# A change to a kernel

A Trainium2 kernel in raw Bass. Each change is traced through the code before it is run; then its result is given, and at the end why.

## The inputs

From the reference program:

~~~python
D_MODEL = 2048
BATCH = 1
SEQ = 256
DEPTH = 1
MIX_WIDTH = D_MODEL
DIFF_WIDTH = MIX_WIDTH // 2
MLA_WIDTH = MIX_WIDTH - DIFF_WIDTH
DH_DIFF = 64
DV_DIFF = 2 * DH_DIFF
H_DIFF = DIFF_WIDTH // DV_DIFF
QK_NOPE = 128
QK_ROPE = 64
QK_HEAD = QK_NOPE + QK_ROPE
V_MLA = 128
H_MLA = MLA_WIDTH // V_MLA
Q_LORA = 512
KV_LORA = 256
ROPE_THETA = 10000.0
D_FF = ((8 * D_MODEL + 3 * 256 - 1) // (3 * 256)) * 256
REL_BUCKETS = 32
REL_MAX_DIST = 128
Q_BLOCK = 128
EPS = 1e-6
Q_DIFF_COLS = H_DIFF * 2 * DH_DIFF
K_DIFF_COLS = H_DIFF * 2 * DH_DIFF
V_DIFF_COLS = H_DIFF * DV_DIFF
IN_COLS = Q_DIFF_COLS + K_DIFF_COLS + V_DIFF_COLS + Q_LORA + KV_LORA + QK_ROPE
N_MEM = 256
BRANCH_W = 1024
N_BRANCH = 3
CHUNK = 128
SG_GROUPS = 8
SG_GROUP_W = BRANCH_W // SG_GROUPS
SSM_GROUP_W = 16
SSM_GROUPS = BRANCH_W // SSM_GROUP_W
SSM_STATE = 64
XA_HEADS = 4
XA_HEAD_DIM = BRANCH_W // XA_HEADS
N_IN = 7 * BRANCH_W + N_BRANCH * D_MODEL
DT_MIN = 1e-3
DT_MAX = 1e-1
EIG_CLIP = 1e-4
def setup_inputs(seed=0):
    out = dict(first_inputs(seed))
    for name, value in second_inputs(seed + 1).items():
        if name != "x":
            out[name + "_2"] = value
    return out
def setup_inputs(seed=0):
    import zlib
    import numpy as np
    out = dict(_drawn_inputs(seed))
    spreads = {}
    factors = {'g_norm1': 8.0,
     'g_q_diff': 8.0,
     'g_k_diff': 8.0,
     'lambda_vecs': 8.0,
     'g_subln': 23.774,
     'g_q_a': 8.0,
     'g_kv_a': 8.0,
     'g_q_mla': 8.0,
     'g_k_mla': 8.0,
     'g_norm2': 7.068,
     'mem_norm_g_2': 41.711,
     'sg_ln_g_2': 42.456,
     'sg_ln_b_2': 64.0,
     'ssm_a_re_2': 64.0,
     'ssm_a_im_2': 26.352,
     'ssm_log_dt_2': 27.616,
     'ssm_b_re_2': 35.032,
     'ssm_b_im_2': 37.008,
     'ssm_c_re_2': 36.416,
     'ssm_c_im_2': 37.72,
     'glu_w_2': 27.0,
     'glu_b_2': 64.0,
     'pre_norm_g_2': 4.963,
     'post_norm_g_2': 8.0,
     'sg_w_2': 2.723,
     'sg_b_2': 8.0,
     'ssm_d_2': 8.0}
    for name, (base, spread) in spreads.items():
        noise = np.random.default_rng([zlib.crc32(name.encode()), seed]).standard_normal(out[name].shape)
        drawn = base * np.exp(spread * noise) if base else spread * noise
        out[name] = __import__('jax').numpy.asarray(drawn.astype(out[name].dtype))
    for name, factor in factors.items():
        out[name] = (out[name] * factor).astype(out[name].dtype)
    return out
~~~

## The kernel

This version passes the check below. Parts that the changes do not touch are left out, as marked.

~~~python
from contextlib import ExitStack, contextmanager
import numpy as np
import concourse.bass as bass
from concourse import mybir
F32 = mybir.dt.float32
F32R = mybir.dt.float32r
ALU = mybir.AluOpType
ACT = mybir.ActivationFunctionType
AXX = mybir.AxisListType.X
P = 128
SEQ = 256
TT = SEQ // P
D = 2048
KD = D // P
W = 512
# ... lines 16 to 21 left out
SLOTS = 4
# ... lines 23 to 62 left out
XG_END, BR0_END, BR2_END, GLU_END, F_END, OUT_END = 112, 160, 208, 216, 264, 296
# ... lines 64 to 71 left out
class Place:
    SERIES = ("raw", "ring", "fold", "unit", "block", "chunk", "ada", "head", "norm", "tanh", "high", "link")
    def __init__(self, engine, name, link):
        self.engine, self.name, self.sem = engine, name, link
        self.n = dict.fromkeys(self.SERIES, 0)
        self.i, self.per = None, {}
    def at(self, series, ahead=0):
        v = self.n[series] + ahead
        return v if self.i is None or not self.per.get(series) else self.i * self.per[series] + v
    def step(self, series, k=1):
        self.n[series] += k
    def slot(self, series, slots):
        assert self.i is None or self.per.get(series, 0) % slots == 0
        return self.n[series] % slots
# ... lines 86 to 90 left out
    def link(self, ins):
        ins.then_inc(self.sem, 1)
        self.step("link")
        self.engine.wait_ge(self.sem, self.at("link"))
# ... lines 95 to 98 left out
        before = dict(self.n)
# ... lines 100 to 108 left out
def build(nc, t, out):
    ctx = ExitStack()
    with ctx:
        def sb(name, shape, dt=F32, stack=ctx):
            return stack.enter_context(nc.sbuf_tensor(name, shape, dt))
        def sem(name):
            return ctx.enter_context(nc.semaphore(name))
        sb("front", [P, 96])
        raw = sb("raw", [P, SLOTS, 2, W])
        w_hi = sb("w_hi", [P, SLOTS, 2, W], F32R)
        w_lo = sb("w_lo", [P, SLOTS, 2, W], F32R)
        x_hi = sb("x_hi", [P, KD, SEQ], F32R)
        x_lo = sb("x_lo", [P, KD, SEQ], F32R)
# ... lines 122 to 125 left out
        gate_row = sb("gate_row", [P, D])
        b_gate = gate_row[:, :].rearrange("p (a n) -> p a n", a=TT)
# ... lines 128 to 133 left out
        mod_cols = sb("mod_cols", [P, 4, KD])
        comb = sb("comb", [P, 3, KD])
        c_act = sb("c_act", [P, 3, KD])
        neg_half = sb("neg_half", [P, 64])
        eps = sb("eps", [P, TT])
        stats = sb("stats", [P, 12, TT])
# ... lines 140 to 147 left out
        part_sums = sb("part_sums", [P, TT, 4])
# ... lines 149 to 155 left out
        with ExitStack() as ph:
            x_tok = sb("x_tok", [P, TT, D], stack=ph)
            m_tok = sb("m_tok", [P, TT, D], stack=ph)
            ring = sb("ring", [P, RING, AW], stack=ph)
            k_tok = sb("k_tok", [P, TT, BW], stack=ph)
            junk0 = sb("junk0", [P, D], stack=ph)
# ... lines 162 to 171 left out
        with ExitStack() as ph:
# ... lines 173 to 186 left out
            with ExitStack() as q:
                squares = sb("squares", [P, 2, D], stack=q)
            bias_t = sb("bias_t", [P, HD, TT, SEQ], stack=ph)
        scaled_mla = lg[:, :, 1, 0:2 * P].rearrange("p s (a n) -> p s a n", a=TT)
        with ExitStack() as ph:
            x1 = sb("x1", [P, TT, D], stack=ph)
            xn = sb("xn", [P, TT, D], stack=ph)
# ... lines 194 to 197 left out
        with ExitStack() as ph:
# ... lines 199 to 209 left out
            m_lo = sb("m_lo", [P, KD, SEQ], F32R, stack=ph)
# ... lines 211 to 221 left out
            out_t = sb("out_t", [P, TT, D], stack=ph)
# ... lines 223 to 225 left out
            with ExitStack() as q:
                m_hi = sb("m_hi", [P, KD, SEQ], F32R, stack=q)
            st = sb("st", [P, 2 * D], stack=ph)
            states = st[:, :].rearrange("p (b r j t) -> p b r j t", b=PHASE_BLOCKS, r=2, t=TAU)
        ln_rows = gate_row[:, :].rearrange("p (k n) -> p k n", k=2)
# ... lines 231 to 239 left out
        psum = ctx.enter_context(nc.psum_tensor("psum", [P, 8, W], F32))
        line_dram = nc.dram_tensor("rel_line", (HD, P, W), F32, kind="Internal").ap()
        x1_dram = nc.dram_tensor("x1_kept", (P, TT * D), F32, kind="Internal").ap()
        landed = [sem(f"landed{i}") for i in range(SLOTS)]
        ring_landed = [sem(f"ring_landed{i}") for i in range(RING)]
        ring_used = sem("ring_used")
        raw_used, hi_ready, units_multiplied = sem("raw_used"), sem("hi_ready"), sem("units_multiplied")
        pair_taken = [sem("pair0_taken"), sem("pair1_taken")]
# ... lines 248 to 251 left out
        norm_asked, norm_given = sem("norm_asked"), sem("norm_given")
        tanh_ready, tanh_used = sem("tanh_ready"), sem("tanh_used")
        act_link, dve_link, pool_link = sem("act_link"), sem("dve_link"), sem("pool_link")
# ... lines 255 to 269 left out
        ssm_in, sgw_in, sgw_masked, parts_set, ln_in, side_in, pe_in = (
            sem(n) for n in ("ssm_in", "sgw_in", "sgw_masked", "parts_set", "ln_in", "side_in", "pe_in"))
        v_copied, v_set, u_copied, z_taken, ya_set = (sem(n) for n in ("v_copied", "v_set", "u_copied", "z_taken", "ya_set"))
        bx_copied, bu_summed, bu_taken, states_set = (sem(n) for n in ("bx_copied", "bu_summed", "bu_taken", "states_set"))
        ssm_cols_set, phases_set, phases_used = (sem(n) for n in ("ssm_cols_set", "phases_set", "phases_used"))
        q_turned, x_max, x_exp, x_wT_set, x_done = (sem(n) for n in ("q_turned", "x_max", "x_exp", "x_wT_set", "x_done"))
        yb_high, yb_low, rs_set = sem("yb_high"), sem("yb_low"), sem("rs_set")
        y_summed, y_squared, y_poly, y_tanh, y_set = (sem("y_" + n) for n in ("summed", "squared", "poly", "tanh", "set"))
# ... lines 278 to 283 stand in the diff
            return x.rearrange("(a p) n -> p a n", p=P)
        def pair(p):
            return psum[:, 2 * p:2 * p + 2, :]
        block = ctx.enter_context(nc.Block())
        @block.sync
        def _(sp):
            pl = Place(sp, "sp", None)
# ... lines 291 to 297 left out
            def load(seg, src=None):
                for kind in seg:
                    k, c = pl.n["fold"] % KD, pl.n["fold"] // KD * AW
                    if kind == "b":
                        s = pl.slot("ring", RING)
# ... lines 303 to 307 left out
                    s = pl.slot("raw", SLOTS)
                    sp.wait_ge(raw_used, pl.at("raw", 1))
                    if kind == "a":
                        sp.dma_start(raw[:, s, :, :].rearrange("p a n -> p (a n)"),
                                     views["w_ada"][:, k, c:c + AW]).then_inc(landed[s], 16)
                        pl.step("fold")
                    else:
                        name, k, c, width = next(src)
                        sp.dma_start(raw[:, s, :, 0:width], views[name][:, k:k + 2, bass.ds(c, width)]).then_inc(landed[s], 16)
                    pl.step("raw")
            def first_weights():
                for name, c in (("xa_wk", 0), ("xa_wv", 0), ("xa_wk", W), ("xa_wv", W)):
                    for k in range(0, KD, 2):
                        yield name, k, c, W
                for b in IN_ORDER:
                    for k in range(0, KD, 2):
# ... lines 324 to 326 left out
            load("b" * KD)
# ... lines 328 to 349 left out
            with pl.loop("ffn", 2, raw=16) as i:
                load(S0 + S0, walk("w_gate", 0, (i + 4) * W, W))
                load(S0 + S0, walk("w_up", 0, (i + 4) * W, W))
            with pl.loop("down", 2, raw=24) as i:
                load("g" * 12, walk("w_down", 0, i * 2 * W, W))
                load("g" * 12, walk("w_down", 0, i * 2 * W + W, W))
            with pl.loop("ffn2", 5, raw=16) as i:
                load(S0 + S0, walk("w_gate", 0, (i + 6) * W, W))
                load(S0 + S0, walk("w_up", 0, (i + 6) * W, W))
            with pl.loop("down2", 2, raw=20) as i:
# ... lines 360 to 367 left out
            with pl.loop("branch2", 4, raw=12) as i:
                load(S0 + S0, walk("w_in_2", 0, i * W + (7 * BW + 2 * D), W))
# ... lines 370 to 372 left out
            with pl.loop("branch1", 4, raw=12) as i:
                load(S0 + S0, walk("w_in_2", 0, i * W + (7 * BW + D), W))
                load(S0, walk("w_branch", 8, i * W, W))
            with pl.loop("w_out_2", 2, raw=16) as i:
                load(S0 + S0, walk("w_out_2", 0, i * 2 * W, W))
                load(S0 + S0, walk("w_out_2", 0, i * 2 * W + W, W))
            for a in range(TT):
                for h in range(2):
                    sp.wait_ge(out_set, 2 * a + h + 1)
                    sp.dma_start(tok_view(out)[:, a, h * BW:(h + 1) * BW], out_t[:, a, h * BW:(h + 1) * BW]).then_inc(stored, 16)
            sp.wait_ge(stored, 16 * 2 * TT)
        @block.tensor
        def _(pe):
            pl = Place(pe, "pe", None)
            pe.sem_inc(units_multiplied, SLOTS)
            pe.sem_inc(raw_used, SLOTS)
            pe.sem_inc(ring_used, RING)
            pe.sem_inc(pair_taken[0], 1)
            pe.sem_inc(pair_taken[1], 1)
# ... lines 392 to 395 left out
            def turn(srcs, rows=P):
                bank = 4 + pl.slot("chunk", 2)
                pe.wait_ge(chunks_taken, pl.at("chunk", 1))
                for j, src in enumerate(srcs):
# ... lines 400 to 408 left out
            def banks_free():
                operand_ready()
                pe.wait_ge(pair_taken[0], (pl.n["block"] + 1) // 2 + 1)
                pe.wait_ge(pair_taken[1], pl.n["block"] // 2 + 1)
# ... lines 413 to 415 left out
            def multiply(seg):
                for kind in seg:
                    if kind != "g":
                        pl.step("fold")
                        pl.step("ring" if kind == "b" else "raw")
                        continue
                    pl.step("raw")
                    b, u, units, width = pl.slot("block", 2), state["u"], state["units"], state["width"]
                    if u == 0:
                        pe.wait_ge(pair_taken[b], pl.at("block", 0) // 2 + 1 if pl.i is None else taken_value(b))
                    pe.wait_ge(raw_used, pl.at("raw", SLOTS))
                    s = pl.slot("unit", SLOTS)
                    for a in range(TT):
                        for kk in range(2):
                            k = state["tile"] + 2 * u + kk
                            cut = slice(a * P, (a + 1) * P)
                            for n, (x, w) in enumerate(((state["hi"], w_hi), (state["lo"], w_hi), (state["hi"], w_lo))):
                                last = pe.matmul(pair(b)[:, a, 0:width], x[:, k, cut], w[:, s, kk, 0:width],
                                                 start=(u == 0 and kk == 0 and n == 0),
                                                 stop=(u == units - 1 and kk == 1 and n == 2))
                    last.then_inc(units_multiplied, 1)
                    pl.step("unit")
# ... lines 438 to 442 left out
            def sum_ada():
                g = pl.n["ada"]
                if g < BY_RING:
                    pe.wait_ge(ring_used, RING + KD * (g + 1))
                elif g in RING_AGAIN:
                    pe.wait_ge(ring_used, RING + KD * (g + 1 - RING_AGAIN[0] + BY_RING))
                else:
                    pe.wait_ge(raw_used, pl.at("raw", SLOTS))
# ... lines 451 to 546 left out
            def score_first():
                for s, bank in enumerate((0, 5)):
                    pe.wait_ge(head_taken, s + 1)
                    if s == 0:
                        pe.wait_ge(pair_taken[0], (pl.n["block"] + 1) // 2 + 1)
# ... lines 552 to 611 left out
            pe.wait_ge(pair_taken[0], (pl.n["block"] + 1) // 2 + 1)
# ... lines 613 to 615 left out
            pe.wait_ge(pair_taken[1], pl.n["block"] // 2 + 1)
# ... lines 617 to 729 left out
            first = pl.n["unit"] + DOWN2
# ... lines 731 to 742 left out
            def up_to(u):
                while pl.n["unit"] - first < u:
                    at = pl.n["unit"] - first
                    if at < 0:
                        if (at + DOWN2) % 10 == 0:
                            begin(f_hi, f_lo, 0, 10)
                    elif at >= F_END:
                        if (at - F_END) % 8 == 0:
                            begin(m_hi, m_lo, 0, 8)
                    elif at < XG_END:
                        if at % 8 == 0:
                            begin(x_hi, x_lo, 0, 8)
                    elif BR2_END <= at < GLU_END:
                        if at % 4 == 0:
                            begin(yb_hi, yb_lo, 0, 4)
                    else:
                        c = (at - (XG_END if at < BR2_END else GLU_END)) % 12
                        if c == 0:
                            begin(x_hi, x_lo, 0, 8)
                        elif c == 8:
                            begin(yo_hi, yo_lo, 0, 4)
                    multiply("g")
            def drive(i):
# ... lines 766 to 768 left out
                for ri in range(2):
                    for j in range(2):
                        q = i % 2 * 2 + j
                        rows = slice(32 * q, 32 * q + 32)
# ... lines 773 to 775 left out
            def read(k):
                pe.wait_ge(states_set, k + 1)
                to = tile(f"read{k}")
                for f in range(2):
                    for ri in range(2):
                        for q in range(4):
                            rows = slice(32 * q, 32 * q + 32)
# ... lines 783 to 948 left out
            up_to(F_END)
            pe.wait_ge(tile_free[0], TILE["m4"] // 2 + 1)
            pe.wait_ge(tile_free[1], TILE["m5"] // 2 + 1)
            for j in range(2):
                up_to(F_END + 4 + j)
                pe.wait_ge(merged_set, 12)
                turn_tokens("m", 6 + j, merged)
            for j in range(2):
# ... lines 957 to 963 stand in the diff
            act.dma_start(ident[:, :], t["ident"]).then_inc(c_in, 16)
            for name, source in WIDE_ROWS.items():
                at, n = ROWS[name]
                act.dma_start(v_rows[at:at + n, :], t[source].rearrange("(k n) -> k n", n=P)).then_inc(
                    c_in if name == "c" else wide_rows_in, 16)
            act.dma_start(b_rows[:, :], t["b_ada"].rearrange("(k n) -> k n", n=P)).then_inc(wide_rows_in, 16)
            act.dma_start(m_tok[:, :, :], tok_view(t["mem_2"])).then_inc(mem_in, 16)
            def split(seg, width=W):
                for kind in seg:
                    if kind == "g":
                        s, r = pl.slot("unit", SLOTS), pl.slot("raw", SLOTS)
                        act.wait_ge(landed[r], pl.landed())
                        act.wait_ge(units_multiplied, pl.at("unit", 1))
                        act.activation(w_hi[:, s, :, 0:width], raw[:, r, :, 0:width], ACT.Copy).then_inc(hi_ready, 1)
                        pl.step("unit")
                    pl.step("raw")
            def high(hi, scales=None, shifts=None, bank=None):
                c = pl.slot("chunk", 2)
# ... lines 982 to 999 left out
            def high_and_split(hi, kinds, scale=None, shift=None):
                for k in range(0, KD, 2):
# ... lines 1002 to 1005 left out
            def all_multiplied():
                act.wait_ge(units_multiplied, pl.at("unit", SLOTS))
            def copy_out(dst, beyond, width=W):
                p = pl.slot("block", 2)
                act.wait_ge(units_multiplied, pl.at("unit", SLOTS - beyond))
                act.activation(dst, pair(p)[:, :, 0:width], ACT.Copy).then_inc(pair_taken[p], 1)
# ... lines 1012 to 1015 left out
            def tanh_out(dst, beyond):
                p = pl.slot("block", 2)
                act.wait_ge(units_multiplied, pl.at("unit", SLOTS - beyond))
                act.wait_ge(tanh_used, pl.at("tanh", 1))
                act.activation(dst, pair(p), ACT.Tanh, scale=0.5).then_inc(tanh_ready, 1)
                pl.step("tanh")
            def mean_square(x, junk, slot):
                for a in range(TT):
                    last = act.activation(junk[a], x[:, a, :], ACT.Square, accum_out=stats[:, slot, a:a + 1])
                    if a == 0:
                        pl.link(last)
                last.then_inc(norm_asked, 1)
                pl.step("norm")
            act.wait_ge(chunks_taken, 2 + 1)
            act.activation(c_act[:, 0, :], col("c", 0, KD), ACT.Tanh, scale=0.5).then_inc(c_tanh, 1)
# ... lines 1031 to 1033 left out
            act.wait_ge(norm_given, 1)
            for a in range(TT):
                act.activation(m_tok[:, a, :], m_tok[:, a, :], ACT.Copy, scale=stats[:, 0, a:a + 1]).then_inc(mem_scaled, 1)
# ... lines 1037 to 1040 left out
            high_all(x_hi, KD, lambda k: col("mem_g", k))
            act.wait_ge(x_in, 16)
            act.wait_ge(norm_asked, 1)
# ... lines 1044 to 1047 left out
            act.wait_ge(norm_given, 2)
            for a in range(TT):
                act.activation(x_tok[:, a, :], x_tok[:, a, :], ACT.Copy, scale=stats[:, 1, a:a + 1]).then_inc(x_scaled, 1)
# ... lines 1051 to 1062 left out
            xa_end = pl.n["unit"] + SLOTS
            split("ggg")
            act.wait_ge(units_multiplied, xa_end)
            for k in range(0, KD, 2):
# ... lines 1067 to 1078 left out
            def evicted():
                act.wait_ge(pair_taken[0], taken_count(0))
                act.wait_ge(pair_taken[1], taken_count(1))
            def square_latent():
                for slot, lo, hi in ((3, 3072, 3584), (4, 3584, 3840)):
                    for a in range(TT):
                        last = act.activation(squares[:, a, 0:hi - lo], proj[:, a, lo:hi], ACT.Square, accum_out=stats[:, slot, a:a + 1])
                    last.then_inc(norm_asked, 1)
                    act.wait_ge(norm_asked, pl.at("norm", 1))
                    pl.step("norm")
            def square_heads(a):
                act.activation(squares[:, a, :], proj[:, a, 0:D], ACT.Square).then_inc(qk_squared, 1)
# ... lines 1091 to 1140 left out
            pl.step("norm", 4)
            all_multiplied()
            def square_out():
                for s in range(2):
                    take_weights(s, stT[:, s, 1, :], pl.at("head", s + 1))
                for s in range(2):
# ... lines 1147 to 1150 left out
                    last.then_inc(norm_asked, 1)
            def high_diff(i):
                for s in range(2):
                    act.wait_ge(head_oT, pl.at("head", s + 1))
                    pl.link(act.activation(turned[:, s, 0:SEQ], psum[:, 4 * s + 3, 256:512], ACT.Identity, scale=comb[:, 2, 0:1]))
                    act.activation(x_hi[:, i * 2 + s:i * 2 + s + 1, :], turned[:, s, 0:SEQ].unsqueeze(1), ACT.Copy).then_inc(head_high, 1)
# ... lines 1157 to 1172 left out
            def square_q(half):
                evicted()
                for a in range(TT):
                    cut = slice(half * 768, (half + 1) * 768)
                    act.activation(squares[:, a, cut], qm[:, a, cut], ACT.Square).then_inc(latent_squared, 1)
# ... lines 1178 to 1283 left out
            first = pl.n["unit"] + DOWN2
            def up_to(u):
                split("g" * (first + u + LEAD - pl.n["unit"]))
# ... lines 1287 to 1297 left out
            def copy_to(dst, ready, b):
                p = pl.slot("block", 2)
                act.wait_ge(units_multiplied, pl.at("unit", SLOTS - LEAD))
                for a in range(TT):
                    last = act.activation(dst[:, a, b * W:(b + 1) * W], pair(p)[:, a, :], ACT.Identity, scale=stats[:, 9, a:a + 1])
                last.then_inc(pair_taken[p], 1)
                pl.step("block")
                act.wait_ge(pair_taken[p], taken_count(p))
                act.sem_inc(ready, 1)
            def tanh_gate():
                p = pl.slot("block", 2)
                act.wait_ge(units_multiplied, pl.at("unit", SLOTS - LEAD))
                act.wait_ge(tanh_used, pl.at("tanh", 1))
                for a in range(TT):
                    last = act.activation(th[:, a, :], pair(p)[:, a, :], ACT.Tanh, scale=half_rs[:, a:a + 1])
# ... lines 1313 to 1317 left out
            def branch_gate():
                p = pl.slot("block", 2)
                tanh_gate()
                act.wait_ge(tanh_ready, pl.at("tanh", 0))
                act.sem_inc(pair_taken[p], 1)
# ... lines 1323 to 1370 left out
            pl.step("norm")
# ... lines 1372 to 1452 left out
            act.wait_ge(units_multiplied, first + BR0_END + SLOTS)
# ... lines 1454 to 1476 left out
            act.wait_ge(units_multiplied, first + BR2_END + SLOTS)
# ... lines 1478 to 1480 left out
            act.wait_ge(units_multiplied, first + GLU_END + SLOTS)
            for c in range(4):
                up_to(224 + 12 * c)
                branch_gate()
                if c < 3:
                    for j in range(2):
                        up_to(231 + 12 * c + j)
                        take_high("m", 2 * c + j, m_hi)
            for j in range(2):
                up_to(F_END + 4 + j)
                take_high("m", 6 + j, m_hi)
# ... lines 1492 to 1503 stand in the diff
            pl = Place(dve, "dve", dve_link)
            link = pl.link
            def work(seg, width=W):
                for kind in seg:
                    r = pl.slot("raw", SLOTS)
                    if kind == "g":
                        s = pl.slot("unit", SLOTS)
                        dve.wait_ge(hi_ready, pl.at("unit", 1))
                        dve.tensor_tensor(w_lo[:, s, :, 0:width], raw[:, r, :, 0:width], w_hi[:, s, :, 0:width].bitcast(F32),
                                          ALU.subtract).then_inc(raw_used, 1)
                        pl.step("unit")
                    else:
                        g, k = pl.n["fold"] // KD, pl.n["fold"] % KD
                        to, c = sums_of(g), c_act[:, 2, k:k + 1]
                        if kind == "b":
                            s = pl.slot("ring", RING)
# ... lines 1520 to 1523 left out
                        else:
                            src = raw[:, r, :, :].rearrange("p a n -> p (a n)")
                            dve.wait_ge(landed[r], pl.landed())
                            dve.wait_ge(raw_used, pl.at("raw", SLOTS))
# ... lines 1528 to 1539 left out
                        last.then_inc(raw_used, 1)
                    pl.step("raw")
            def take_ada(g):
                dve.wait_ge(ada_summed, g + 1)
                if g // 2 in (2, 5):
                    c = g % 2 * AW
                    row = gate_row[:, c:c + AW].rearrange("p (a n) -> p a n", a=2)
# ... lines 1547 to 1550 left out
            def low(hi, lo, from_turned=False, bank=None):
                c = pl.slot("chunk", 2)
# ... lines 1553 to 1560 left out
            def low_and_work(kinds, from_turned=False):
                for k in range(0, KD, 2):
                    low(x_hi[:, k:k + 2, :], x_lo[:, k:k + 2, :], from_turned)
                    work(kinds)
            def plain(copies):
                c = pl.slot("chunk", 2)
# ... lines 1567 to 1571 left out
            plain([(col("c", 0, KD), 0, KD)])
            dve.wait_ge(c_tanh, 1)
            dve.wait_ge(chunks_taken, pl.at("chunk", 2))
            link(dve.scalar_tensor_tensor(c_act[:, 1, :], c_act[:, 0, :], 1.0, col("c", 0, KD), ALU.add, ALU.mult))
            link(dve.tensor_scalar(c_act[:, 2, :], c_act[:, 1, :], 0.5, None, ALU.mult))
            work("bbbb")
            plain([(b_cols[:, :], 0, 96), (cols[:, KD:], P + KD, NROWS - KD)])
# ... lines 1579 to 1585 left out
            dve.tensor_reduce(lam[:, 0:2], lv[:, :, 0, :], AXX, ALU.add).then_inc(lam_dots, 1)
            def row(k):
                return sm[:, k, :]
            for k in range(0, KD, 2):
# ... lines 1590 to 1593 left out
            pl.step("norm", 2)
# ... lines 1595 to 1608 left out
            dve.scalar_tensor_tensor(comb[:, 0, :], mod_cols[:, 1, :], 1.0, col("g_norm1", 0, KD), ALU.add, ALU.mult).then_inc(comb_set, 1)
            dve.wait_ge(dt_ready, 1)
            link(dve.tensor_scalar(row(2), row(0), -1e-4, None, ALU.min))
            for g in range(2):
                cut = slice(64 * g, 64 * g + 64)
                dve.tensor_scalar(sm[:, 3, cut], sm[:, 2, cut], ldt[:, g:g + 1], None, ALU.mult)
                last = dve.tensor_scalar(sm[:, 4, cut], sm[:, 1, cut], ldt[:, g:g + 1], None, ALU.mult)
# ... lines 1616 to 1646 left out
            for k in range(0, KD, 2):
# ... lines 1648 to 1650 left out
            def scale_latent():
                dve.wait_ge(norm_given, pl.at("norm", 2))
                for slot, lo, hi in ((3, 3072, 3584), (4, 3584, 3840)):
                    for a in range(TT):
                        last = dve.tensor_scalar(proj[:, a, lo:hi], proj[:, a, lo:hi], stats[:, slot, a:a + 1], None, ALU.mult)
                last.then_inc(c_scaled, 1)
                pl.step("norm", 2)
            def sum_heads(a):
                dve.wait_ge(qk_squared, a + 1)
                last = dve.tensor_reduce(head_stats[:, a * 32:a * 32 + 32], squares[:, a, :].rearrange("p (g n) -> p g n", n=64), AXX, ALU.add)
                if a == 1:
                    last.then_inc(norm_asked, HD // 2)
            heads_given = pl.n["norm"] + 2
            qk_scale = head_stats[:, :].rearrange("p (a g) -> p a g", a=TT)
            def stage_diff(i, s, ahead=0):
                dve.wait_ge(norm_given, heads_given + i + ahead + 1)
                if i + ahead:
                    dve.wait_ge(head_turned, 2 * (i + ahead - 1) + s + 1)
                for n in range(2):
                    h = 2 * (i + ahead) + s
                    src = proj[:, :, 1024 * n + P * h:1024 * n + P * (h + 1)].rearrange("p a (c d) -> p a c d", c=2)
                    by = qk_scale[:, :, 16 * n + 2 * h:16 * n + 2 * h + 2].unsqueeze(3).to_broadcast([P, TT, 2, 64])
                    last = dve.tensor_tensor(staged[:, s, 2 * n:2 * n + 2, :].rearrange("p a (c d) -> p a c d", c=2), src, by, ALU.mult)
                last.then_inc(head_staged, 1)
            def scores_diff(i, ahead, heads=(0, 1)):
                for s in heads:
# ... lines 1677 to 1681 left out
                    bias = bias_t[:, h:h + 1, :, :].rearrange("p h a k -> p h (a k)").to_broadcast([P, 2, W])
                    link(dve.scalar_tensor_tensor(lg[:, s, :, :], psum[:, b:b + 2, :], SC_DIFF, bias, ALU.mult, ALU.add))
                    dve.tensor_reduce(small[:, s, 0:4], lg[:, s, :, :].rearrange("p c (a k) -> p (c a) k", a=TT), AXX, ALU.max,
# ... lines 1685 to 1732 left out
            def take_out(s, h, from_turned, dst, src):
                dve.wait_ge(head_high, h)
                dve.tensor_tensor(dst, src.unsqueeze(1), from_turned, ALU.subtract).then_inc(head_done, 1)
# ... lines 1736 to 1749 left out
            def scale_diff():
                for s in range(2):
                    dve.wait_ge(norm_given, pl.at("norm", s + 1))
# ... lines 1753 to 1795 left out
            def sum_q(half):
# ... lines 1797 to 1800 left out
                last.then_inc(norm_asked, 1)
# ... lines 1802 to 1805 left out
            def sum_k(half):
# ... lines 1807 to 1813 left out
                last.then_inc(norm_asked, 1)
# ... lines 1815 to 1832 left out
            dve.wait_ge(norm_given, pl.at("norm", 2))
# ... lines 1834 to 1880 left out
            for i in range(HD // 2 - 1):
                if i == 0:
                    dve.wait_ge(norm_given, pl.at("norm", 2))
# ... lines 1884 to 1897 left out
            def add_gated(b, beyond, signal=True):
                p = pl.slot("block", 2)
                cut = slice(b * W, (b + 1) * W)
                dve.wait_ge(units_multiplied, pl.at("unit", SLOTS - beyond))
                gate = gate_row[:, cut].unsqueeze(1).to_broadcast([P, TT, W])
                dve.tensor_tensor(xn[:, :, cut], pair(p), gate, ALU.mult).then_inc(pair_taken[p], 1)
                pl.step("block")
                dve.wait_ge(pair_taken[p], (pl.n["block"] + 1 - p) // 2 + 1)
# ... lines 1906 to 1923 left out
            def sum_parts(slot, sem, count):
                dve.wait_ge(sem, count)
                dve.tensor_reduce(stats[:, slot, 0:TT], part_sums[:, :, :], AXX, ALU.add).then_inc(norm_asked, 1)
            sum_parts(8, x1_squared, 4)
            dve.wait_ge(norm_given, pl.at("norm", 1))
            pl.step("norm")
            for cut in (slice(0, W), slice(W, D)):
                for a in range(TT):
                    dve.tensor_scalar(xn[:, a, cut], x1[:, a, cut], stats[:, 8, a:a + 1], None, ALU.mult).then_inc(xn_set, 1)
# ... lines 1933 to 1937 left out
            def gate_hidden():
                p = pl.slot("block", 2)
                dve.wait_ge(tanh_ready, pl.at("tanh", 1))
                dve.scalar_tensor_tensor(hid[:, :, :], hid[:, :, :], 1.0, pair(p), ALU.add, ALU.mult).then_inc(pair_taken[p], 1)
                pl.step("block")
            def up_hidden(beyond):
                p = pl.slot("block", 2)
                dve.wait_ge(units_multiplied, pl.at("unit", SLOTS - beyond))
                dve.wait_ge(pair_taken[1 - p], taken_now(1 - p))
                dve.scalar_tensor_tensor(hid[:, :, :], hid[:, :, :], 0.5, pair(p), ALU.mult, ALU.mult).then_inc(pair_taken[p], 1)
                pl.step("block")
                pl.step("tanh")
                dve.wait_ge(pair_taken[p], taken_now(p))
                dve.sem_inc(hidden_set, 1)
                dve.sem_inc(tanh_used, 1)
            def low_hidden(at):
                for k in range(2):
                    cut = bass.ds(at + 2 * k, 2)
# ... lines 1956 to 1990 left out
            first = pl.n["unit"] + DOWN2
            def up_to(u):
                work("g" * (first + u + LEAD - pl.n["unit"]))
            th = acc[:, :, :]
            def gate_into(dst, b, by=0.5):
                p = pl.slot("block", 2)
                dve.wait_ge(tanh_ready, pl.at("tanh", 1))
                cut = dst[:, :, b * W:(b + 1) * W]
# ... lines 1999 to 2005 left out
                dve.sem_inc(pair_taken[p], 1)
# ... lines 2007 to 2104 left out
            def merge(c, first_branch=False):
                g = pl.slot("block", 2)
                dve.wait_ge(tanh_ready, pl.at("tanh", 1))
                dve.wait_ge(units_multiplied, pl.at("unit", SLOTS - LEAD))
                link(dve.scalar_tensor_tensor(th, th, 1.0, pair(1 - g), ALU.add, ALU.mult))
                dve.sem_inc(pair_taken[1 - g], 1)
# ... lines 2111 to 2140 left out
            dve.wait_ge(norm_given, pl.at("norm", 1))
# ... lines 2142 to 2162 left out
            last.then_inc(norm_asked, 1)
# ... lines 2164 to 2166 left out
            dve.wait_ge(norm_given, pl.at("norm", 1))
# ... lines 2168 to 2354 left out
            for b in range(2):
                up_to(212 + 4 * b)
                p = pl.slot("block", 2)
                cut = slice(b * W, (b + 1) * W)
                dve.wait_ge(units_multiplied, pl.at("unit", SLOTS - LEAD))
                dve.wait_ge(tanh_used, pl.at("tanh", 1))
                link(dve.tensor_tensor(th, pair(p), glu_row[:, cut].unsqueeze(1).to_broadcast([P, TT, W]), ALU.add))
                dve.sem_inc(pair_taken[p], 1)
# ... lines 2363 to 2366 left out
                for a in range(TT):
                    n = TILE[f"y{b}{a}"]
                    dve.wait_ge(tile_full, n + 1)
                    link(dve.scalar_tensor_tensor(y_a[:, a, cut], th[:, a, :], 1.0, psum[:, 4 + n % 2, :], ALU.add, ALU.mult))
                    dve.sem_inc(tile_free[n % 2], 1)
                for a in range(TT):
                    last = dve.scalar_tensor_tensor(y_a[:, a, cut], y_a[:, a, cut], gate_rs[:, a:a + 1], b_gate[:, a, cut],
# ... lines 2374 to 2380 left out
            for c in range(4):
                up_to(228 + 12 * c)
                merge(c)
                if c < 3:
                    for j in range(2):
                        up_to(231 + 12 * c + j)
                        take_low("m", 2 * c + j, 12 + 2 * c + j + 1, m_hi, m_lo)
            for j in range(2):
                up_to(F_END + 4 + j)
                take_low("m", 6 + j, 18 + j + 1, m_hi, m_lo)
            dve.wait_ge(post_in, 16)
            for b in range(4):
# ... lines 2393 to 2409 stand in the diff
                                             ALU.mult, ALU.add).then_inc(out_set, 1)
        @block.gpsimd
        def _(pool):
            pl = Place(pool, "pool", pool_link)
            pool.memset(ones[:, :], 1.0).then_inc(consts_set, 1)
            pool.memset(neg_half[:, :], -0.5).then_inc(consts_set, 1)
            pool.memset(eps[:, :], EPS).then_inc(consts_set, 1)
            lines = {"sg_b": "sg_b_2", "ssm_d": "ssm_d_2"}
            for name, (at, n) in ROWS.items():
# ... lines 2419 to 2421 left out
                if name in ("g_q_diff", "g_k_diff"):
                    for j in range(2):
                        pool.dma_start(v_rows[at:at + 1, j * 64:j * 64 + 64], src.unsqueeze(0)).then_inc(rows_in, 16)
# ... lines 2425 to 2429 left out
            for k, name in enumerate(("ssm_a_re_2", "ssm_a_im_2")):
                pool.dma_start(sm[:, k, :], t[name].rearrange("(j g) n -> j (g n)", g=2)).then_inc(small_in, 16)
            pool.dma_start(ldt[:, :], t["ssm_log_dt_2"].rearrange("(j g) -> j g", g=2)).then_inc(small_in, 16)
            for k, name in enumerate(("cos", "sin")):
                pool.dma_start(rope[:, k, :, :], tok_view(t[name])).then_inc(small_in, 16)
            pool.dma_start(side[:, :], t["side"]).then_inc(side_in, 16)
            def inverse_root(slot, width, count, at=0):
                pool.wait_ge(norm_asked, pl.at("norm", 1))
                v = (head_stats if slot is None else stats[:, slot])[:, at:at + width]
                pl.link(pool.tensor_scalar(v, v, 1.0 / count, EPS, ALU.mult, ALU.add))
                pool.tensor_tensor(v, v, neg_half[:, 0:width], ALU.pow).then_inc(norm_given, 1)
                pl.step("norm")
            pool.wait_ge(consts_set, 3)
            pool.wait_ge(small_in, 16 * SMALL_DMAS)
            pool.tensor_copy(rb_wide[:, :].rearrange("p (h j) -> p h j", h=HD),
                             rb_rows[:, :].unsqueeze(2).to_broadcast([32, HD, P // HD])).then_inc(heads_spread, 1)
            inverse_root(0, TT, D)
            inverse_root(1, TT, D)
            pool.dma_start(gate_row[:, :], t["b_ada"][2 * D:3 * D].partition_broadcast(P)).then_inc(gate_b_in, 16)
            pool.wait_ge(line_set, 1)
            pool.dma_start(line_dram.rearrange("h (j r) n -> (h j) r n", r=HD),
                           rb_line[:, :].unsqueeze(1).to_broadcast([P, HD, W])).then_inc(line_out, 16)
            pool.wait_ge(line_out, 16)
            pool.wait_ge(chunks_taken, 2 + 2 + 8 + 1 + 4 + 8)
            for k, name in enumerate(("g_q_mla", "g_k_mla")):
                pool.dma_start(pe_gain[:, k, :], t[name][P:P + 64].partition_broadcast(P)).then_inc(pe_in, 16)
            inverse_root(3, TT, 512)
            inverse_root(4, TT, 256)
            pool.wait_ge(norm_asked, pl.at("norm", 1))
# ... lines 2459 to 2462 left out
            for pair_ in range(HD // 2):
                v = by_pair[:, :, :, 4 * pair_:4 * pair_ + 4]
                pl.link(pool.tensor_scalar(v, v, 1.0 / 64, EPS, ALU.mult, ALU.add))
                pool.tensor_tensor(v, v, neg_half[:, 0:16].rearrange("p (a n g) -> p a n g", a=TT, n=2), ALU.pow).then_inc(norm_given, 1)
                pl.step("norm")
            with pl.loop("diff", HD // 2, norm=2) as i:
                for s in range(2):
                    pool.wait_ge(norm_asked, pl.at("norm", 1))
                    v = stats[:, 5 + s, 0:TT]
                    pl.link(pool.tensor_tensor(v, v, eps[:, 0:TT], ALU.add))
                    pool.tensor_tensor(v, v, neg_half[:, 0:TT], ALU.pow).then_inc(norm_given, 1)
                    pl.step("norm")
            def half_root(first, half):
                pool.wait_ge(norm_asked, pl.at("norm", 1))
                v = head_stats[:, first:first + 16].rearrange("p (a h) -> p a h", a=TT)[:, :, 4 * half:4 * half + 4]
                pl.link(pool.tensor_scalar(v, v, 1.0 / 192, EPS, ALU.mult, ALU.add))
                pool.tensor_tensor(v, v, neg_half[:, 0:8].rearrange("p (a h) -> p a h", a=TT), ALU.pow).then_inc(norm_given, 1)
                pl.step("norm")
# ... lines 2481 to 2485 left out
            inverse_root(8, TT, D)
            pool.wait_ge(x1_set, 1)
            pool.dma_start(gate_row[:, :], t["b_ada"][5 * D:6 * D].partition_broadcast(P)).then_inc(gate_b_in, 16)
            pool.wait_ge(units_multiplied, DOWN1_END + SLOTS)
            for k, name in enumerate(("ssm_b_re_2", "ssm_b_im_2")):
                pool.dma_start(prep_b[k], t[name].rearrange("(j g) p h -> (g p) j h", g=2)).then_inc(ssm_in, 16)
            for k, name in enumerate(("ssm_c_re_2", "ssm_c_im_2")):
# ... lines 2493 to 2499 left out
            inverse_root(9, TT, D)
# ... lines 2501 to 2503 left out
            f3 = [ssm_cols[:, 3 + k, :].unsqueeze(2).to_broadcast([P, 32, 16]) for k in range(2)]
# ... lines 2505 to 2519 left out
            def phases(k):
                b, cut = k % 2, slice(8 * k, 8 * k + 8)
# ... lines 2522 to 2527 left out
                pool.tensor_copy(decay[:, b], ssm_cols[:, 2, cut].unsqueeze(2).to_broadcast([P, 8, TAU]))
                pl.link(pool.tensor_copy(e[:, :, :, 0], ssm_cols[:, 0:2, cut]))
                pool.memset(decay[:, b, :, 0], 0.0)
                n = 1
                while n < TAU:
                    old, new = e[:, :, :, 0:n], e[:, :, :, n:2 * n]
                    cos, sin = (e[:, i:i + 1, :, n - 1:n].to_broadcast([P, 2, 8, n]) for i in range(2))
# ... lines 2535 to 2540 left out
                pl.link(pool.tensor_tensor(turn_64[:, b], e[:, :, :, TAU - 1], ssm_cols[:, 2:3, cut].to_broadcast([P, 2, 8]), ALU.mult))
                pool.sem_inc(phases_set, 1)
            phases(0)
            for k, name in enumerate(("sg_ln_g_2", "sg_ln_b_2")):
                pool.dma_start(ln_rows[:, k, :], t[name].partition_broadcast(P)).then_inc(ln_in, 16)
            inverse_root(10, TT, 1)
            phases(1)
            pool.wait_ge(z_taken, 1)
            pool.dma_start(glu_row, t["glu_b_2"].partition_broadcast(P)).then_inc(glu_row_in, 16)
            phases(2)
            phases(3)
            pool.wait_ge(yb_set, 2)
# ... lines 2553 to 2559 stand in the diff
def constants():
    rel = np.arange(-(SEQ - 1), SEQ)
    n = np.abs(rel)
    large = 8 + (np.log(np.maximum(n, 1).astype(np.float32) / np.float32(8)) / np.float32(np.log(16.0)) * np.float32(8)).astype(np.int32)
    bucket = np.where(rel > 0, 16, 0) + np.where(n < 8, n, np.minimum(large, 15))
    onehot = np.zeros((32, W), np.float32)
    onehot[bucket, np.arange(2 * SEQ - 1)] = 1.0
# ... lines 2567 to 2574 left out
def kernel(**inputs):
# ... lines 2576 to 2580 left out
    for name, value in inputs.items():
# ... lines 2582 to 2584 left out
        elif name == "w_branch_2":
            a = a.reshape(-1, D)
# ... lines 2587 to 2599 left out
~~~

## The check

Each version is built for the chip and then run in the instruction-level simulator with its race detector on. The run must end, and the outputs must be finite and agree with the reference within bounds. A version can fail by a data race, a semaphore race, a deadlock, NaN or inf, wrong values, a read of memory that it has not written, or a refusal by the build. The simulator fills memory that was never written with NaN and refuses most reads of bytes that still belong to an earlier tile.

## Change 1, to the kernel above

~~~diff
--- before.py
+++ after.py
@@ -278,6 +278,7 @@
         q_copied, yx_set, glu_row_in, glu_summed, yb_set = (sem(n) for n in ("q_copied", "yx_set", "glu_row_in", "glu_summed", "yb_set"))
         merged_set, post_in, x1_back_in, out_squared, out_set, stored = (
             sem(n) for n in ("merged_set", "post_in", "x1_back_in", "out_squared", "out_set", "stored"))
+        tokens_multiplied = sem("tokens_multiplied")
         def rows_view(w):
             return w.rearrange("(k p) n -> p k n", p=P)
         def tok_view(x):
@@ -957,7 +958,23 @@
                 up_to(F_END + 6 + j)
                 n = TILE[f"m{6 + j}"]
                 pe.wait_ge(tile_free[n % 2], n // 2 + 1)
-            up_to(OUT_END)
+            up_to(OUT_END - SLOTS)
+            b = pl.slot("block", 2)
+            for a in range(TT):
+                cut = slice(a * P, (a + 1) * P)
+                for i in range(SLOTS):
+                    s = (pl.n["unit"] + i) % SLOTS
+                    if a == 0:
+                        pe.wait_ge(raw_used, pl.at("raw", SLOTS) + i + 1)
+                    for kk in range(2):
+                        k = KD - 2 * SLOTS + 2 * i + kk
+                        for n, (x, w) in enumerate(((m_hi, w_hi), (m_lo, w_hi), (m_hi, w_lo))):
+                            last = pe.matmul(pair(b)[:, a, :], x[:, k, cut], w[:, s, kk, :], start=False,
+                                             stop=(i == SLOTS - 1 and kk == 1 and n == 2))
+                last.then_inc(tokens_multiplied, 1)
+            pl.step("raw", SLOTS)
+            pl.step("unit", SLOTS)
+            pl.step("block")
         @block.scalar
         def _(act):
             pl = Place(act, "act", act_link)
@@ -1492,12 +1509,18 @@
             for b in range(4):
                 split("g" * max(0, first + min(F_END + 8 * b + 8 + LEAD, OUT_END) - pl.n["unit"]))
                 p = pl.slot("block", 2)
-                act.wait_ge(units_multiplied, first + F_END + 8 * b + 8 + SLOTS)
+                if b < 3:
+                    act.wait_ge(units_multiplied, first + F_END + 8 * b + 8 + SLOTS)
                 for a in range(TT):
+                    if b == 3:
+                        act.wait_ge(tokens_multiplied, a + 1)
                     last = act.activation(gel[:, :, :], pair(p)[:, a, :].rearrange("p (k t) -> p k t", k=2), ACT.Square,
                                           accum_out=part_sums[:, a, b:b + 1])
                     pl.link(last)
-                act.sem_inc(out_squared, 1)
+                    if b == 3:
+                        act.sem_inc(out_squared, 1)
+                if b < 3:
+                    act.sem_inc(out_squared, 1)
                 pl.step("block")
         @block.vector
         def _(dve):
@@ -2393,17 +2416,19 @@
                 work("g" * max(0, first + min(F_END + 8 * b + 8 + LEAD, OUT_END) - pl.n["unit"]))
                 p = pl.slot("block", 2)
                 cut = slice(b * W, (b + 1) * W)
-                dve.wait_ge(out_squared, b + 1)
-                last = dve.tensor_tensor(out_t[:, :, cut], pair(p), gate_row[:, cut].unsqueeze(1).to_broadcast([P, TT, W]), ALU.mult)
                 if b < 3:
-                    last.then_inc(pair_taken[p], 1)
+                    dve.wait_ge(out_squared, b + 1)
+                    dve.tensor_tensor(out_t[:, :, cut], pair(p), gate_row[:, cut].unsqueeze(1).to_broadcast([P, TT, W]),
+                                      ALU.mult).then_inc(pair_taken[p], 1)
                     pl.step("block")
-                else:
-                    link(last)
-            sum_parts(11, out_squared, 4)
-            dve.wait_ge(norm_given, pl.at("norm", 1))
             dve.wait_ge(x1_back_in, 16)
             for a in range(TT):
+                dve.wait_ge(tokens_multiplied, a + 1)
+                link(dve.tensor_tensor(out_t[:, a, cut], pair(p)[:, a, :], gate_row[:, cut], ALU.mult))
+                dve.wait_ge(out_squared, 3 + a + 1)
+                dve.tensor_reduce(stats[:, 11, a:a + 1], part_sums[:, a, :], AXX, ALU.add).then_inc(norm_asked, 1)
+                dve.wait_ge(norm_given, pl.at("norm", 1))
+                pl.step("norm")
                 for h in range(2):
                     half = slice(h * BW, (h + 1) * BW)
                     dve.scalar_tensor_tensor(out_t[:, a, half], out_t[:, a, half], stats[:, 11, a:a + 1], x1_back[:, a, half],
@@ -2553,7 +2578,8 @@
             pool.dma_start(gate_row[:, :], t["post_norm_g_2"].partition_broadcast(P)).then_inc(post_in, 16)
             pool.wait_ge(merged_set, 9)
             pool.dma_start(y_ax[:, :], x1_dram).then_inc(x1_back_in, 16)
-            inverse_root(11, TT, D)
+            for a in range(TT):
+                inverse_root(11, 1, D, a)
             for s_, n_ in ((rows_in, 16 * ROW_DMAS), (x1_back_in, 16), (line_out, 16), (x1_out, 16 * 4), (post_in, 16)):
                 pool.wait_ge(s_, n_)
 _OUT = (1, SEQ, D)
~~~

### Trace

1. Hunks in order.
- The semaphore hunk adds `tokens_multiplied`.
- The PE tail stops `up_to` at `OUT_END - SLOTS` = 292. It then multiplies the last four units token half by token half into `pair(b)`, with one increment of `tokens_multiplied` per half and none of `units_multiplied`.
- ACT, for b = 3, waits on `tokens_multiplied` per half and increments `out_squared` per half.
- DVE, for the last block, multiplies per half into `out_t`, reduces `part_sums[:, a, :]` into `stats[:, 11, a:a+1]`, and steps `norm` per half.
- Pool runs `inverse_root(11, 1, D, a)` twice.

2. Do the four held-back units address the right tiles? The w_out_2 blocks begin at offsets 264, 272, 280 and 288, since `(at - F_END) % 8 == 0` calls `begin(m_hi, m_lo, 0, 8)`. `up_to(292)` leaves block 3 at u = 4. The old rule `k = state["tile"] + 2 * u + kk` would give 8 to 15. The new `k = KD - 2 * SLOTS + 2 * i + kk` gives 8, 9 for i = 0 and 14, 15 for i = 3, the same tiles. The slot `(pl.n["unit"] + i) % SLOTS` matches `pl.slot("unit", SLOTS)` for each unit, and the four slots are distinct, so holding all four through a = 1 is possible.

3. Are the weights ready? `multiply` steps `raw` first and then waits `pl.at("raw", SLOTS)`, so with R tiles done the next wait is R + 1 + 4. The new wait is R + 4 + i + 1: R+5 for i = 0, R+8 for i = 3. These are equal to the old values. DVE increments `raw_used` on the subtraction that reads `w_hi` after `hi_ready`, so both parts are present. The a = 1 pass needs no repeat wait, because the same queue already passed all four.

4. Is the accumulation still right? `start` was True only at u = 0, kk = 0, n = 0 for each a. The two halves are in separate banks of the pair, so neither clears the other's bits. The new matmuls use `start=False` and add to units 0 to 3. The order within each half is unchanged, so the sum is the same. `stop` is at i = 3, kk = 1, n = 2.

5. Does the missing `units_multiplied` strand a waiter? PE gives 4 at the start and one per unit up to absolute first + 291, so the total reaches first + 296. The last `split` unit is first + 295 and waits `pl.at("unit", 1)` = first + 296, met exactly. ACT's b = 2 wait is first + 264 + 24 + 4 = first + 292, also met. The b = 3 wait, first + 300, would have hung, and `if b < 3:` excludes it. No overwrite of the four slots follows, as unit 295 is the last.

6. Does block 3 write over unread PSUM? Its u = 0 goes through `multiply`, with the `pair_taken[b]` wait. The increment comes from DVE's b = 1 product, which still waits `out_squared` first. That is intact for b < 3.

7. `out_squared` counts: b = 0, 1, 2 give 1, 2, 3. For b = 3, a = 0 gives 4 and a = 1 gives 5, each after `pl.link(last)`, so after the square completes. DVE waits `3 + a + 1` = 4, then 5. Only ACT increments it, in order, so each value has one meaning. The reduction at a = 0 reads `part_sums[:, 0, :]` while ACT may write `part_sums[:, 1, 3]`, disjoint bytes.

8. The norm handshake: call the count N. DVE's reduction raises `norm_asked` to N+1, Pool's first `inverse_root` waits N+1 and raises `norm_given` to N+1, and DVE waits that and steps. The second trip uses N+2 on both sides. Pool's slice is `stats[:, 11][:, a:a+1]` with `neg_half[:, 0:1]`, both [P, 1], and count D remains. Pool operands are in SBUF. No cycle appears: a = 1 of PE and ACT does not wait on DVE's tail.

9. DVE names after the loop: `p` and `cut` keep their b = 3 values. `work` for b = 3 still runs before the tail, so the last `raw_used` increments are issued before DVE blocks. `x1_back_in` comes from a DMA gated by `merged_set`, 9, not by this tail. `pair(p)[:, a, :]`, `gate_row[:, cut]` and `out_t[:, a, cut]` are all [P, 512], with one PSUM tensor input, which is legal.

10. `out_t` reads: the final operation reads all of `out_t[:, a, half]`. The b < 3 products carry no link, but the linked b = 3 product follows them on the FIFO DVE queue, and further waits follow. SP stores of half 0 touch `out_t[:, 0, ...]` while DVE writes only `out_t[:, 1, ...]`.

11. Who touches which bank in the tail? PE writes pair half 1 while ACT and DVE read half 0: different banks, no clash. Now ACT against DVE on one half. ACT does `act.wait_ge(tokens_multiplied, a + 1)` then the Square of `pair(p)[:, a, :]`. DVE does `dve.wait_ge(tokens_multiplied, a + 1)` then `tensor_tensor(... pair(p)[:, a, :], gate_row ...)`. Does anything separate them? The removed line `dve.wait_ge(out_squared, b + 1)` did, for b = 3. The new `dve.wait_ge(out_squared, 3 + a + 1)` comes after the product, guarding only the reduction. ACT has no wait on DVE either.

12. With a = 0, `tokens_multiplied` = 1 releases both engines at the same increment, and both stream 512 fp32 columns of all 128 partitions from one bank. With a = 1 the same can repeat. The Trainium skill's PSUM page counts a ScalarE read against a VectorE read of one bank and quadrant as a collision, reported as a hardware error with mostly wrong data for the readers. Both being reads therefore does not excuse the overlap. The printed code elsewhere orders the pair: `gate_hidden` waits `tanh_ready` before reading the bank ACT read, and b < 3 retains `out_squared`.

13. Weighing: indices, counts, accumulation and the norm handshake all close. The one open access is DVE's product of block 3 beside ACT's square of the same bank, unordered on both trips and released by one semaphore value. No earlier deadlock or wrong value was found. The remaining doubt is whether the race detector reports read against read on a bank; if it does not, the arithmetic would agree with the reference. The forecast is a PSUM bank conflict.

Verdict before the run: it fails with a data race (chance of passing: 32 in 100).

### Result

The version failed with a data race.

~~~text
PsumBankConflict: PSUM bank conflict (core 0): Activation READ(psum) and the earlier DVE READ(psum) both use PSUM bank 0, partitions 0-31, and nothing orders them: the earlier instruction is DVE instruction #1692 and engine Activation is only synchronized with DVE instructions through #1691.
Prior Instruction I-18477 : DVE TensorTensor wait:S[tokens_multiplied]>=1 out=[dt.float32@out_t_set+1536:[[4096, 128], [1, 512]]] in=[dt.float32@psum_set:[[4096, 128], [1, 512]], dt.float32@gate_row_set+1536:[[2048, 128], [1, 512]]] op=AluOpType.mult  update:S[dve_link]++1
Current Instruction I-14885 : ACT Activation wait:S[tokens_multiplied]>=1 out=[dt.float32@gel_set:[[512, 128], [1, 512]], dt.float32@part_sums_set+3:[[8, 128], [1, 1]]] in=[dt.float32@psum_set:[[4096, 128], [1, 512]], 0, 1, 0] func=ActivationFunctionType.Square  update:S[act_link]++1
~~~

## Trying a fix

Steps 11 and 12 found this fault: DVE instruction #1692 (I-18477) and ACT I-14885 both wait `tokens_multiplied` >= 1 and read bank 0. The repair must order the pair; moving the `out_squared` wait ahead of the product does so for both halves.

~~~diff
--- before.py
+++ after.py
@@ -2425,6 +2425,6 @@
             for a in range(TT):
                 dve.wait_ge(tokens_multiplied, a + 1)
+                dve.wait_ge(out_squared, 3 + a + 1)
                 link(dve.tensor_tensor(out_t[:, a, cut], pair(p)[:, a, :], gate_row[:, cut], ALU.mult))
-                dve.wait_ge(out_squared, 3 + a + 1)
                 dve.tensor_reduce(stats[:, 11, a:a + 1], part_sums[:, a, :], AXX, ALU.add).then_inc(norm_asked, 1)
                 dve.wait_ge(norm_given, pl.at("norm", 1))
~~~

`out_squared` reaches 4 + a only after ACT's linked square of half a, so DVE's product now starts after that read has completed. ACT waits for nothing in DVE's tail, so the earlier wait closes no cycle, and no count changes. PE works in the other bank during half 0. The remaining risk is a second fault hidden by this one, in the per-half norm handshake or the held-back units; their counts close. Chance of passing: 88 in 100.

The patched version passed the check.

The run confirms that ordering ACT's square before DVE's product clears the conflict in both halves, and that nothing behind it fails; the patched version was not run on a chip. The patch cures the fault. It gives up only the overlap of the two reads of one half; DVE may still work on half 0 beside ACT on half 1. DVE's `tokens_multiplied` wait stays, now implied by `out_squared`. The held-back units and the per-half handshake stay in place.

## Why change 1 failed

The rule is on the Trainium skill's PSUM page: two engines must not access one bank and quadrant at once, even for two reads. The old tail kept it with `dve.wait_ge(out_squared, b + 1)` ahead of the block 3 product. On a chip an overlap raises `PSUM_COLLISION` and readers mostly get wrong data. One semaphore value releases both streams, so overlap is likely there (not run).

The trace in hindsight. The forecast was right. Steps 11 and 12 decided it and hold. Step 10 is false in one detail that does no harm: the store of `out_t[:, 0, 0:BW]` may start at `out_set` 1 while DVE still writes the other columns of `out_t[:, 0, ...]`; the bytes are disjoint. Recounted, these numbers stand: raw waits R+5 to R+8, k from 8 to 15, first + 296 as both the total and the last split wait, `out_squared` 4 and 5. The doubt in step 13, whether read against read is reported, is settled: it is. The patched version, which keeps the held-back units and the per-half norm handshake, supports steps 2 to 9 in the simulator. No step leaned decisively on left-out lines.

To carry over. When a tail is split into halves and a wait is moved or narrowed, check that any two engines' accesses to one PSUM bank and quadrant, reads included, are still ordered, in whichever direction: a shared wait on the producing matmul orders neither reader against the other.
